# Forward pass of stacked RWKV, attention, gMLP and convolution layers

A Trainium2 kernel in Tile, and a series of changes to it. Each change is traced through the code, then its result is given.

The kernel runs two A layers (RWKV pairs, attention, gMLP, gated FFN) and two B layers (attention with sink and bias, convolution, two FFNs, a gated projection) on 256 tokens. `wload` brings weights in by DMA and splits each into an F32R high and low part; `mm3` adds three products into a PSUM bank of the mm or, in `fmulti`, the aux tag. Side work such as `attention_b`, `conv` and `norm` is written as generators; `Order` advances them between projections, and its times fix only the order in which the code emits instructions. PSUM is shared by the tags mm, aux and rec, SBUF by tags with fixed `bufs`. Semaphores follow from the tracked tile accesses, and a tile waits at its first write for a free slot of its tag.

## The inputs

The reference program's inputs, by name, type and shape:

~~~text
x: float32 [1, 256, 1024]
c: float32 [1, 1024]
w_ada: float32 [2, 1024, 6144]
b_ada: float32 [2, 6144]
norm_mix: float32 [2, 1024]
w_in: float32 [2, 1024, 7424]
rwkv_mu: float32 [2, 1792]
rwkv_w0: float32 [2, 512]
rwkv_w_up: float32 [2, 64, 512]
rwkv_a0: float32 [2, 512]
rwkv_a_up: float32 [2, 64, 512]
rwkv_g_up: float32 [2, 128, 512]
rwkv_k_k: float32 [2, 512]
rwkv_k_a: float32 [2, 512]
rwkv_r_k: float32 [2, 8, 64]
rwkv_gn_w: float32 [2, 512]
rwkv_gn_b: float32 [2, 512]
gmlp_ln_g: float32 [2, 512]
gmlp_ln_b: float32 [2, 512]
gmlp_w_s: float32 [2, 8, 128, 128]
gmlp_b_s: float32 [2, 8, 128]
w_branch: float32 [2, 3, 512, 1024]
w_out: float32 [2, 1024, 1024]
norm_ffn: float32 [2, 1024]
ffn_w_up: float32 [2, 1024, 5632]
ffn_conv_w: float32 [2, 3, 2816]
ffn_conv_b: float32 [2, 2816]
ffn_w_down: float32 [2, 2816, 1024]
norm_final: float32 [1024]
p_2: float32 [2, 1, 256, 256]
rel_bias_2: float32 [32, 8]
norm_ffn1_2: float32 [2, 1024]
w_ffn1_in_2: float32 [2, 1024, 5632]
w_ffn1_out_2: float32 [2, 2816, 1024]
norm_mix_2: float32 [2, 1024]
w_in_2: float32 [2, 1024, 3840]
q_norm_2: float32 [2, 64]
k_norm_2: float32 [2, 64]
sink_2: float32 [2, 8]
conv_w_2: float32 [2, 31, 512]
conv_b_2: float32 [2, 512]
conv_ln_g_2: float32 [2, 512]
conv_ln_b_2: float32 [2, 512]
w_attn_out_2: float32 [2, 512, 1024]
w_conv_out_2: float32 [2, 512, 1024]
w_o_2: float32 [2, 1024, 1024]
norm_ffn2_2: float32 [2, 1024]
w_ffn2_in_2: float32 [2, 1024, 5632]
w_ffn2_out_2: float32 [2, 2816, 1024]
norm_pe_2: float32 [2, 1024]
w_pe_gate_2: float32 [2, 1024, 1024]
w_pe_proj_2: float32 [2, 256, 1024]
~~~

## The kernel

This version passes the check below. Parts that the changes do not touch are left out, as marked.

~~~python
from contextlib import ExitStack
import math
import numpy as np
import concourse.bass as bass
import concourse.tile as tile
from concourse import mybir
F32 = mybir.dt.float32
F32R = mybir.dt.float32r
AF = mybir.ActivationFunctionType
ALU = mybir.AluOpType
AX = mybir.AxisListType
PSUM = bass.MemoryType.PSUM
DRAM = bass.MemoryType.DRAM
MUL, ADD, SUB, MAX = ALU.mult, ALU.add, ALU.subtract, ALU.max
S = 256
D = 1024
NF = 22
DEPTH = 2
NT = 511
C1 = -0.5 * math.exp(-0.5)
ADA_EVERY = 0.65
PTAPS = 8
PBANKS = (4, 2, 2)
PACE = 0.8
VA = {}
VB = {}
def _cols(table, spec):
    at = 0
    for name, n in spec:
        table[name] = at
        at += n
    return at
NVA = _cols(VA, [("norm_mix", 8), ("norm_ffn", 8), ("mu", 14), ("w0", 4), ("a0", 4), ("k_k", 4), ("k_a", 4),
                 ("r_k", 4), ("gn_w", 4), ("gn_b", 4), ("cw0", 22), ("cw1", 22), ("cw2", 22), ("cb", 22), ("ada", 48), ("ln_g", 4), ("ln_b", 4)])
NVB = _cols(VB, [("norm_ffn1", 8), ("norm_mix", 8), ("norm_ffn2", 8), ("norm_pe", 8), ("qn", 4), ("kn", 1),
                 ("cw", 124), ("cb", 4), ("lg", 4), ("lb", 4)])
CA = {}
NCA = _cols(CA, [("ident", 128), ("blk", 128), ("blk2", 2), ("smask", 128), ("lev", 384), ("eye", 64), ("scan", 256),
                 ("cos", 256), ("sin", 256), ("lnc", 384), ("causal", 128)])
class K:
    def __init__(self, tc, ctx, ins):
        self.tc, self.nc, self.ins = tc, tc.nc, ins
        E = ctx.enter_context
        self.const = E(tc.tile_pool(name="const", bufs=1))
        self.xp = E(tc.tile_pool(name="xp", bufs=9))
        self.hp = E(tc.tile_pool(name="hp", bufs=17))
        self.wk = E(tc.tile_pool(name="wk", bufs=5))
        self.pm = E(tc.tile_pool(name="pm", bufs=PBANKS[0], space=PSUM))
        self.pa = E(tc.tile_pool(name="pa", bufs=PBANKS[1], space=PSUM))
        self.pr = E(tc.tile_pool(name="pr", bufs=PBANKS[2], space=PSUM))
        self.dr = E(tc.tile_pool(name="dr", bufs=1, space=DRAM))
        self.n = 0
        self.bg = []
        self.due = 0.0
        self.wps = []
        self.turn = {"raw": 0, "split": 0}
        nc = self.nc
        self.ones = self.const.tile([128, 128], F32, name="ones")
        nc.vector.memset(self.ones, 1.0 / D)
        self.cols = {}
        self.ca = self.const.tile([128, NCA], F32, name="ca")
    def load_ident(self):
        self.nc.sync.dma_start(self.ca[:, :128], self.ins["ca"][:, :128])
    def load_consts(self):
        m = CA["cos"]
        self.nc.sync.dma_start(self.ca[:, 128:m], self.ins["ca"][:, 128:m])
        self.nc.sync.dma_start(self.ca[:, m:], self.ins["ca"][:, m:])
    def c(self, name, n):
        return self.ca[:, CA[name]:CA[name] + n]
    def k(self, value):
        if value not in self.cols:
            t = self.const.tile([128, 1], F32, name=f"k{len(self.cols)}")
            self.nc.vector.memset(t, value)
            self.cols[value] = t
        return self.cols[value]
    def nm(self, p="t"):
        self.n += 1
        return f"{p}{self.n}"
    def x1(self):
        return self.xp.tile([128, S], F32, tag="x", name=self.nm("x"))
    def tmp(self, n=512):
        if n <= S:
            return self.wk.tile([128, S], F32, tag="t1", name=self.nm("t"), bufs=8)[:, :n]
        return self.wk.tile([128, 512], F32, tag="t2", name=self.nm("t"), bufs=4)[:, :n]
    def h1(self):
        return self.hp.tile([128, S], F32, tag="h", name=self.nm("h"))
    def ps(self):
        return self.pm.tile([128, 512], F32, tag="mm", name=self.nm("ps"))
    def rec(self):
        return self.pr.tile([128, 512], F32, tag="rec", name=self.nm("rec"))
    def aux(self):
        return self.pa.tile([128, 512], F32, tag="aux", name=self.nm("aux"))
    def ring(self, kind):
        pools = [(p, n) for p, nr, ns in self.wps for n in [nr if kind == "raw" else ns] if n]
        order = [(p, n) for r in range(max(n for _, n in pools)) for p, n in pools if r < n]
        i = self.turn[kind]
        self.turn[kind] += 1
        return order[i % len(order)]
    def wload(self, src, n):
        nc = self.nc
        step = 1024 if n % 1024 == 0 else 768
        parts = []
        for a in range(0, n, step):
            m = min(n - a, step)
            p, b = self.ring("raw")
            raw = p.tile([128, 1024], F32, tag="raw", bufs=b, name=self.nm("raw"))
            nc.sync.dma_start(raw[:, :m], src[:, a:a + m])
            p, b = self.ring("split")
            hi = p.tile([128, 1024], F32R, tag="hi", bufs=b, name=self.nm("hi"))
            lo = p.tile([128, 1024], F32R, tag="lo", bufs=b, name=self.nm("lo"))
            nc.scalar.copy(hi[:, :m], raw[:, :m])
            nc.vector.tensor_tensor(lo[:, :m], raw[:, :m], hi[:, :m], SUB)
            parts.append((hi, lo))
        self.tick()
        def get(c, w=128):
            i, o = c // step, c % step
            return parts[i][0][:, o:o + w], parts[i][1][:, o:o + w]
        return get
    def tick(self, step=ADA_EVERY):
        self.due += step
        while self.due >= 1:
            self.due -= 1
            if self.bg:
                self.bg.pop(0)()
    def weights(self, pool, raw, split):
        self.wps.append((pool, raw, split))
    def mm3(self, ps, w, x, first, last):
        mm = self.nc.tensor.matmul
        mm(ps, w[0], x[0], start=first, stop=False)
        mm(ps, w[0], x[1], start=False, stop=False)
        mm(ps, w[1], x[0], start=False, stop=last)
    def fpair(self, w, x, kt, cols, ps=None):
        ps = self.ps() if ps is None else ps
        for i, c in enumerate(cols):
            for k in range(kt):
                self.mm3(ps[:, i * S:(i + 1) * S], w(c + k * 128), x[k], k == 0, k == kt - 1)
        return ps
    def fmulti(self, ws, x, kt, cols):
        ps = [[self.ps()[:, :S], self.aux()[:, :S]] for _ in ws]
        for k in range(kt):
            for w, p in zip(ws, ps):
                for i, c in enumerate(cols):
                    self.mm3(p[i], w(c + k * 128), x[k], k == 0, k == kt - 1)
        return ps
# ... lines 145 to 154 left out
    def split(self, src, scale=None, pool=None, tag="h", **kw):
        nc = self.nc
        pool = pool or self.hp
        h = pool.tile([128, S], F32R, tag=tag, name=self.nm("h"), **kw)
        l = pool.tile([128, S], F32R, tag=tag, name=self.nm("l"), **kw)
        if scale is None:
            nc.scalar.copy(h, src)
            nc.vector.tensor_tensor(l, src, h, SUB)
        else:
            nc.scalar.activation(h, src, AF.Copy, scale=scale)
            nc.vector.scalar_tensor_tensor(l, src, scale, h, MUL, SUB)
        return h, l
# ... lines 167 to 187 left out
    def rms(self, x, spread=True, tail=False, both=False):
        r = self.inv_rms(self.mean_sq(x, None, tail))
        b = self.spread(r, spread)
        return (r, b) if both else b
    def inv_rms(self, ms):
        nc = self.nc
        r = self.wk.tile([128, 4], F32, tag="st", name=self.nm("rc"), bufs=4)[:, :2]
        nc.scalar.activation(r, ms, AF.Sqrt, bias=self.k(1e-6))
        nc.vector.reciprocal(r, r)
        return r
    def spread(self, r, copy=True):
# ... lines 199 to 204 left out
        o = self.wk.tile([128, S], F32, tag="rstd", name=self.nm("r"), bufs=2)
        nc.scalar.copy(o, ps[:, :S])
        return o
    def headsum(self, sq, n, ps=None):
        nc = self.nc
        ps = self.aux() if ps is None else ps
        for i in range(n):
            for t in range(2):
                o = (i * 2 + t) * 2
                nc.tensor.matmul(ps[:, o:o + 2], sq[:, i * S + t * 128:i * S + t * 128 + 128], self.c("blk2", 2), start=True, stop=True)
        return ps[:, :n * 4]
    def headback(self, r, i, ps):
        nc = self.nc
        for t in range(2):
            o = (i * 2 + t) * 2
            nc.tensor.matmul(ps[:, t * 128:t * 128 + 128], r[:, o * 64:o * 64 + 128], self.c("ident", 128), start=True, stop=True)
    def headrstd(self, sq, n, scale, eps, ps=None):
# ... lines 222 to 224 left out
        v = self.wk.tile([128, 20], F32, tag="hr", name=self.nm("hv"), bufs=8)[:, :m]
        nc.vector.tensor_scalar(v, ps, scale, eps, MUL, ADD)
        r = self.wk.tile([128, 20], F32, tag="hr", name=self.nm("hr"), bufs=8)[:, :m]
        nc.scalar.sqrt(r, v)
        nc.vector.reciprocal(r, r)
        u = self.wk.tile([128, 20], F32, tag="hr", name=self.nm("hu"), bufs=8)[:, :m]
# ... lines 231 to 233 left out
        w = self.tmp(m * 64)
        nc.vector.tensor_tensor(v3(w, m), r.unsqueeze(2).to_broadcast([128, m, 64]), u.unsqueeze(2).to_broadcast([128, m, 64]), MUL)
        return w
class Order:
    def __init__(self):
        self.now = 0.0
        self.live = []
        self.done = set()
    def add(self, name, gen, delay=0.5):
        self.live.append([self.now + delay, len(self.live), name, gen])
    def _step(self, e):
        try:
            e[0] = max(e[0], self.now - 2.0) + PACE * next(e[3])
        except StopIteration:
            self.live.remove(e)
            self.done.add(e[2])
    def advance(self, dt):
        self.now += dt
        while self.live:
            e = min(self.live, key=lambda q: q[0])
            if e[0] > self.now:
                break
            self._step(e)
    def finish(self, *names):
        while not all(n in self.done for n in names):
            e = min(self.live, key=lambda q: q[0])
            self.now = max(self.now, e[0])
            self._step(e)
def v3(t, a):
    return t.rearrange("p (a b) -> p a b", a=a)
def ada_task(G, l, f, mods, cact):
    def run():
        nc = G.nc
        p, b = G.ring("raw")
        raw = p.tile([128, D], F32, tag="raw", bufs=b, name=G.nm("raw"))
        nc.sync.dma_start(raw, G.ins["w_ada"][l, f // 2, :, (f % 2) * D:(f % 2) * D + D])
        nc.vector.scalar_tensor_tensor(raw, raw, 1.0, cact, MUL, MUL, accum_out=mods[f // 8][:, f % 8:f % 8 + 1])
    return run
class LayerA:
    def __init__(self, G, l, pool, cact, first=None, late=None):
        nc = G.nc
        self.G, self.l = G, l
        self.pool = p = pool
        self.vec = p.tile([128, NVA], F32, tag="vec", name=G.nm("vec"))
        nc.sync.dma_start(self.vec, G.ins["va"][l])
        self.mods = [p.tile([128, 8], F32, tag=f"mod{i}", name=G.nm("mod")) for i in range(6)]
        self.lora = p.tile([128, 512], F32, tag="lora", name=G.nm("lora"), bufs=1)
        self.gup = p.tile([128, 512], F32, tag="gup", name=G.nm("gup"), bufs=1)
        if first is None:
            self.load_small()
        else:
            for n, j in enumerate((0, 4, 1, 5, 2, 6, 3, 7)):
                if n == 6:
                    late()
                raw = first.tile([128, 2, D], F32, tag="ada", bufs=8, name=G.nm("raw"))
                nc.sync.dma_start(raw, v3(G.ins["w_ada"][l, j], 2))
                for h in range(2):
                    f = 2 * j + h
                    nc.vector.scalar_tensor_tensor(raw[:, h, :], raw[:, h, :], 1.0, cact, MUL, MUL, accum_out=self.mods[f // 8][:, f % 8:f % 8 + 1])
        G.bg += [ada_task(G, l, f, self.mods, cact) for f in range(0 if first is None else 16, 48)]
    def load_small(self):
        G = self.G
        G.nc.sync.dma_start(self.lora, G.ins["lora"][self.l])
        G.nc.sync.dma_start(self.gup, G.ins["g_up"][self.l])
    def col(self, name, i=0):
        return self.vec[:, VA[name] + i:VA[name] + i + 1]
    def cols(self, name, n):
        return self.vec[:, VA[name]:VA[name] + n]
def mod_cols(G, L, i, norm):
    nc = G.nc
    sh = L.pool.tile([128, 8], F32, tag=f"sh{i}", name=G.nm("sh"))
    a = L.pool.tile([128, 8], F32, tag=f"am{i}", name=G.nm("am"))
    at = VA["ada"] + 24 * i
    for k in range(0, 8, 2):
        c = slice(k, k + 2)
        nc.vector.tensor_tensor(sh[:, c], L.mods[3 * i][:, c], L.vec[:, at + k:at + k + 2], ADD)
        nc.vector.tensor_tensor(a[:, c], L.mods[3 * i + 1][:, c], L.vec[:, at + 8 + k:at + 10 + k], ADD)
        nc.vector.scalar_tensor_tensor(a[:, c], a[:, c], 1.0, L.vec[:, VA[norm] + k:VA[norm] + k + 2], ADD, MUL)
    return a, sh
def gate_cols(G, L, i, factor):
    nc = G.nc
    g = L.pool.tile([128, 8], F32, tag=f"gt{i}", name=G.nm("gt"))
    nc.vector.tensor_tensor(g, L.mods[3 * i + 2], L.vec[:, VA["ada"] + 24 * i + 16:VA["ada"] + 24 * i + 24], ADD)
    if factor != 1.0:
        nc.vector.tensor_scalar(g, g, factor, None, MUL)
    return g
def modulated(G, x, a, sh):
    nc = G.nc
    r = G.rms(x, False, True)
    out = []
    for k in range(8):
        t = G.tmp(S)
        nc.vector.tensor_tensor(t, x[k], r, MUL)
        nc.scalar.activation(t, t, AF.Identity, scale=a[:, k:k + 1], bias=sh[:, k:k + 1])
        out.append(G.split(t))
    return out
def halves(ps):
    return ps if isinstance(ps, list) else [ps[:, :S], ps[:, S:]]
def shifted(G, L, ps, ids, mp, tag, bufs):
    nc = G.nc
    z = mp.tile([128, 2, S], F32, tag=tag, name=G.nm("z"), bufs=bufs)
    for i, f in enumerate(ids):
        p = halves(ps)[i]
        nc.scalar.activation(z[:, i, :], p, AF.Copy, scale=L.omm[:, f:f + 1])
        nc.vector.scalar_tensor_tensor(z[:, i, 1:], p[:, :S - 1], L.col("mu", f), z[:, i, 1:], MUL, ADD)
    return z
BUFS = dict(P=1, iP=1, kkn=1, kp=1, BK=1, AR=2, bv=2, uv=8, SA=1, SR=2, BT=2, AT=2, Q=4, R=2, X=2, Y=2, W=2, ST=3, y=2)
def rwkv_pair(G, L, mp, p, zk, zr, zv, zwa, tw, sg, out, O):
# ... lines 342 to 350 left out
    def big(tag, shape):
        return mp.tile([128] + shape, F32, tag=tag, name=G.nm(tag), bufs=BUFS[tag])
    def ch(t):
        return t.rearrange("p (c j) -> p c j", j=64)
# ... lines 355 to 377 left out
    rin = G.wk.tile([128, 20], F32, tag="hr", name=G.nm("rin"), bufs=8)[:, :4]
# ... lines 379 to 395 left out
    BK = big("BK", [2, 4, 64])
# ... lines 397 to 399 left out
    AR = big("AR", [4, 2, 64])
# ... lines 401 to 403 left out
    Pe = G.wk.tile([128, 4], F32, tag="Pe", name=G.nm("Pe"), bufs=2)
# ... lines 405 to 414 left out
    UV = [big("uv", [128]) for _ in range(4)]
# ... lines 416 to 422 left out
    def stack(c):
        return BK[:, c // 2, 2 * (c % 2):2 * (c % 2) + 2, :]
    SA, SR = big("SA", [2, 4, 64]), big("SR", [2, 4, 64])
# ... lines 426 to 434 left out
    BT = big("BT", [4, 128])
# ... lines 436 to 440 left out
    WV = big("W", [2, 128])
# ... lines 442 to 449 left out
    AT = big("AT", [4, 64])
# ... lines 451 to 453 left out
    def lev(m):
        return G.ca[:, CA["lev"] + 64 * m:CA["lev"] + 64 * m + 64].unsqueeze(1).to_broadcast([128, 4, 64])
    yield 0.6
    Q = big("Q", [4, 64])
    tt(Q, AT, lev(0), MUL)
    tt(Q, Q, G.c("eye", 64).unsqueeze(1).to_broadcast([128, 4, 64]), ADD)
    for m in range(1, 6):
        yield 0.7
        R = big("R", [4, 64])
        nc.vector.transpose(R.rearrange("p a b -> p (a b)"), Q.rearrange("p a b -> p (a b)"))
        X = big("X", [4, 64])
# ... lines 465 to 471 left out
        Y = big("Y", [S])
# ... lines 473 to 481 left out
        Q = nQ
# ... lines 483 to 486 left out
    ST = None
    for c in range(4):
        bu = 64 if c % 2 == 0 else 0
        U = UV[c]
# ... lines 491 to 527 left out
        if c < 3:
            ST = nST
# ... lines 530 to 546 left out
    o = mp.tile([128, S], F32, tag="yr", name=G.nm("yr"), bufs=4)
    stt(o, y, L.col("gn_b", p), ps[:, :S], ADD, MUL)
    out[p] = o
def rope(G, mp, ps):
    nc = G.nc
    tt = nc.vector.tensor_tensor
    rot = G.tmp()
    for q, s in ((0, 32), (32, 0), (64, 96), (96, 64)):
        nc.scalar.copy(rot[q:q + 32, :], ps[s:s + 32, :])
    qk = mp.tile([128, 512], F32, tag="qk", name=G.nm("qk"), bufs=2)
    tt(v3(qk, 2), v3(ps, 2), G.c("cos", S).unsqueeze(1).to_broadcast([128, 2, S]), MUL)
    tt(v3(rot, 2), v3(rot, 2), G.c("sin", S).unsqueeze(1).to_broadcast([128, 2, S]), MUL)
    tt(qk, qk, rot, ADD)
    return qk
def attention_a(G, mp, qk, V, pair, out):
    nc = G.nc
    mm = nc.tensor.matmul
    tt = nc.vector.tensor_tensor
    ident = G.c("ident", 128)
    scs, pts = [], []
    parts = ((0, 0, 128), (1, 128, 384))
    for hh in range(2):
        bs = 64 * hh
        sp = G.aux()
        mm(sp[:, 0:128], qk[bs:bs + 64, 0:128], qk[bs:bs + 64, 256:384], start=True, stop=True)
        mm(sp[:, 128:384], qk[bs:bs + 64, 128:256], qk[bs:bs + 64, 256:512], start=True, stop=True)
        yield 0.7
        sc = G.tmp(384)
        nc.vector.scalar_tensor_tensor(sc, sp[:, :384], 0.125, G.c("lnc", 384), MUL, ADD)
        st = G.wk.tile([128, 4], F32, tag="st", name=G.nm("st"), bufs=4)
        for q, a, b in parts:
            nc.vector.tensor_reduce(st[:, q:q + 1], sc[:, a:b], AX.X, MAX, negate=True)
            nc.scalar.activation(sc[:, a:b], sc[:, a:b], AF.Exp, bias=st[:, q:q + 1], accum_out=st[:, 2 + q:3 + q])
        scs.append((sc, st))
    yield 1.8
    for sc, st in scs:
        nc.vector.reciprocal(st[:, 2:4], st[:, 2:4])
        for q, a, b in parts:
            nc.scalar.activation(sc[:, a:b], sc[:, a:b], AF.Copy, scale=st[:, 2 + q:3 + q])
    yield 1.0
    for sc, st in scs:
        tp = G.aux()
        for q in range(3):
            nc.tensor.transpose(tp[:, q * 128:q * 128 + 128], sc[:, q * 128:q * 128 + 128], ident)
        yield 0.5
        pt = G.tmp(384)
        nc.scalar.copy(pt, tp[:, :384])
        pts.append(pt)
    yield 0.6
    po = G.aux()
    for hh in range(2):
        bs = 64 * hh
        h = 2 * pair + hh
        pt = pts[hh]
        v0, v1 = V[0][:, h * 64:h * 64 + 64], V[1][:, h * 64:h * 64 + 64]
        mm(po[bs:bs + 64, 0:128], v0, pt[:, 0:128], start=True, stop=True)
        mm(po[bs:bs + 64, 128:256], v0, pt[:, 128:256], start=True, stop=False)
        mm(po[bs:bs + 64, 128:256], v1, pt[:, 256:384], start=False, stop=True)
    yield 0.6
    out[pair] = G.split(po[:, :S], pool=mp, tag="ys", bufs=9)
def mix_a(G, L, x, l, mp, pre, dbg=None):
    nc = G.nc
# ... lines 609 to 615 left out
    L.omm = L.pool.tile([128, 14], F32, tag="omm", name=G.nm("omm"))
    nc.vector.tensor_scalar(L.omm, L.cols("mu", 14), -1.0, 1.0, MUL, ADD)
    L.half = L.pool.tile([128, 16], F32, tag="halfc", name=G.nm("halfc"))
# ... lines 619 to 623 left out
    L.lnb = L.pool.tile([128, 4], F32, tag="lnb", name=G.nm("lnb"))
    nc.vector.tensor_scalar(L.lnb, L.cols("ln_b", 4), float(D), None, MUL)
    L.rkblk = []
    for p in range(4):
        t = mp.tile([128, 128], F32, tag=f"rkb{p}", name=G.nm("rkb"))
        nc.vector.tensor_scalar(t, G.c("blk", 128), 64.0, L.col("r_k", p), MUL, MUL)
        L.rkblk.append(t)
    def pair(i):
        return G.fpair(G.wload(w_in[l, i], 2048), h, 8, (0, 1024))
    O = Order()
    cost = 5.2
    first = G.fmulti(pre or [G.wload(w_in[l, i], 2048) for i in (12, 6)], h, 8, (0, 1024))
    zg = shifted(G, L, first[0], (12, 13), mp, "zg", 1)
    zwa, zgg = zg[:, 0, :], zg[:, 1, :]
    tw = zwa
# ... lines 639 to 641 left out
    nc.vector.tensor_scalar(sg, sg, 0.5, 0.5, MUL, ADD)
    yr, ya, yg = [None] * 4, [None] * 4, [None] * 4
    zkr, zv = {}, {}
    V = [mp.tile([128, 512], F32, tag="V", name=G.nm("V"), bufs=2) for _ in range(2)]
    gv = []
    gu = []
    def z_kr(p):
        zkr[p] = shifted(G, L, pair(6 + p) if p else first[1], (4 + p, p), mp, "zkr", 3)
        O.advance(cost)
    def z_v(j):
        z = shifted(G, L, first[2] if j == 0 and len(first) > 2 else pair(10 + j), (8 + 2 * j, 9 + 2 * j), mp, "zv", 1)
        zv[2 * j], zv[2 * j + 1] = z[:, 0, :], z[:, 1, :]
        O.advance(cost)
    def start(p):
        O.add(f"r{p}", rwkv_pair(G, L, mp, p, zkr[p][:, 0, :], zkr[p][:, 1, :], zv[p], zwa, tw, sg, yr, O), 1.0)
    def values(i):
        w = G.wload(w_in[l, 4 + i], 2048)
        for t in range(2):
            ps = G.tpair(w, h, t)
            nc.scalar.copy(V[t][:, i * 256:i * 256 + 256], ps[:, :256])
            O.advance(cost / 2)
    def heads(i):
        qk = rope(G, mp, pair(i))
        O.add(f"a{i}", attention_a(G, mp, qk, V, i, ya), 2.5)
        O.advance(cost)
    def gmlp_v():
        gv.extend(mp.tile([128, 512], F32, tag="V", name=G.nm("gv"), bufs=2) for _ in range(2))
        for i in range(2):
            w = G.wload(w_in[l, 15 + i], 2048)
            for t in range(2):
                ps = G.tpair(w, h, t)
                act(gv[t][:, i * 256:i * 256 + 256], ps[:, :256], AF.Gelu_apprx_tanh)
                O.advance(cost / 2)
    def gmlp_u(i):
        u = mp.tile([128, 2, S], F32, tag="qk", name=G.nm("gu"), bufs=2)
        act(u, v3(pair(13 + i), 2), AF.Gelu_apprx_tanh)
        gu.append(u)
        O.advance(cost)
# ... lines 680 to 690 left out
    def gmlp_norm(t):
        st = G.wk.tile([128, 6], F32, tag="bn", name=G.nm("bn"), bufs=2)
        nc.vector.bn_stats(st, gv[t])
        ag = G.wk.tile([128, 4], F32, tag="ag", name=G.nm("ag"), bufs=2)
# ... lines 695 to 713 left out
    def gates(n):
        out = []
        for dp in range(4):
            g = mp.tile([128, 512], F32, tag="gate", name=G.nm("gate"), bufs=4)
# ... lines 718 to 721 left out
    def branch(n, y, gate):
        for dp in range(4):
# ... lines 724 to 726 left out
            if merged[dp] is None:
                merged[dp] = mp.tile([128, 512], F32, tag="mg", name=G.nm("mg"), bufs=4)
# ... lines 729 to 743 left out
    ws = mp.tile([128, 8, 128], F32, tag="ws", name=G.nm("ws"), bufs=1)
    nc.sync.dma_start(ws, G.ins["w_s"][l])
    bsp = mp.tile([128, 4, 128], F32, tag="bsp", name=G.nm("bsp"), bufs=1)
# ... lines 747 to 788 left out
def down(G, s, w_out, evac):
    out = []
    for d in range(8):
        ps = G.ps()
        for c in range(2):
            w = G.wload(w_out[d, c], 11 * 128)
            for k in range(11):
                G.mm3(ps[:, :S], w(k * 128), s[c * 11 + k], c + k == 0, c == 1 and k == 10)
        o = G.x1()
        evac(d, o, ps[:, :S])
        out.append(o)
    return out
def ffn_a(G, L, x, l, mp):
    nc = G.nc
    stt = nc.vector.scalar_tensor_tensor
    am, sh = mod_cols(G, L, 1, "norm_ffn")
    h = modulated(G, x, am, sh)
    s = []
    first = G.fmulti([G.wload(G.ins["ffn_up"][l, f], 2048) for f in range(2)], h, 8, (0, 1024))
    for f in range(NF):
        ps = first[f] if f < 2 else G.fpair(G.wload(G.ins["ffn_up"][l, f], 2048), h, 8, (0, 1024))
        a, g = halves(ps)
        t = G.tmp(S)
        nc.scalar.activation(t, a, AF.Identity, scale=L.col("cw2", f), bias=L.col("cb", f))
        stt(t[:, 1:], a[:, :S - 1], L.col("cw1", f), t[:, 1:], MUL, ADD)
        stt(t[:, 2:], a[:, :S - 2], L.col("cw0", f), t[:, 2:], MUL, ADD)
        nc.scalar.activation(t, t, AF.Gelu_apprx_tanh)
        nc.vector.tensor_tensor(t, t, g, MUL)
        s.append(G.split(t, pool=mp, tag="s", bufs=46))
    gt = gate_cols(G, L, 1, 1.0)
    return down(G, s, G.ins["ffn_down"][l], lambda d, o, ps: stt(o, ps, gt[:, d:d + 1], x[d], MUL, ADD))
class LayerB:
    def __init__(self, G, l, pool):
        nc = G.nc
        self.vec = pool.tile([128, NVB], F32, tag="vecb", name=G.nm("vec"))
        nc.sync.dma_start(self.vec, G.ins["vb"][l])
        self.sink = pool.tile([128, 8], F32, tag="sink", name=G.nm("sink"))
        nc.sync.dma_start(self.sink, G.ins["sink"][l].to_broadcast([128, 8]))
    def col(self, name, i=0):
        return self.vec[:, VB[name] + i:VB[name] + i + 1]
def norm_b(G, L, x, norm):
    xs = [G.split(x[k], L.col(norm, k)) for k in range(8)]
    return xs, G.rms(x)
def ffn_b(G, xs, r, x, w_in, w_out, mp):
    nc = G.nc
    rb = r.unsqueeze(1).to_broadcast([128, 2, S])
    s = []
    for f in range(NF):
        ps = G.fpair(G.wload(w_in[f], 2048), xs, 8, (0, 1024))
        gu = G.tmp()
        nc.vector.tensor_tensor(v3(gu, 2), v3(ps, 2), rb, MUL)
        sg = G.tmp(S)
        nc.scalar.activation(sg, gu[:, :S], AF.Silu)
        nc.vector.tensor_tensor(sg, sg, gu[:, S:], MUL)
        s.append(G.split(sg, pool=mp, tag="s", bufs=46))
    return down(G, s, w_out, lambda d, o, ps: nc.vector.scalar_tensor_tensor(o, ps, 0.5, x[d], MUL, ADD))
def bias_rows(G, pool):
    nc = G.nc
    oh = pool.tile([33, 512], F32, tag="oh", name="onehot")
    nc.sync.dma_start(oh, G.ins["onehot"])
    rel = pool.tile([33, 8], F32, tag="rel", name="rel")
    nc.vector.memset(rel, -1e9)
    nc.sync.dma_start(rel[0:32, :], G.ins["rel_bias"])
    sk = G.dr.tile([8, 128, 512], F32, name="skew")
    ps = G.aux()
    nc.tensor.matmul(ps[0:8, :], rel, oh, start=True, stop=True)
    t = pool.tile([8, 512], F32, tag="ohb", name="ohb")
    nc.scalar.copy(t, ps[0:8, :])
    nc.sync.dma_start(sk, t.unsqueeze(1).to_broadcast([8, 128, 512]))
    return sk
def bias_table(G, pool, sk):
    bias = pool.tile([128, 8, 2, 256], F32, tag="bias", name="bias")
    for q in range(2):
        src = bass.AP(tensor=sk.tensor, offset=sk.offset + 127 + (128 if q == 0 else 0), ap=[[511, 128], [128 * 512, 8], [1, 256]])
        G.nc.sync.dma_start(bias[:, :, q, :], src)
    return bias
def attention_b(G, mp, qn, kn, V, bias, sink, j, out):
    nc = G.nc
    mm = nc.tensor.matmul
    tt = nc.vector.tensor_tensor
    act = nc.scalar.activation
    ident = G.c("ident", 128)
    scs, pts = [], []
    for kv in range(2):
        bs = 64 * kv
        h = 4 * kv + j
        sp = G.aux()
        for q in range(2):
            mm(sp[:, q * S:(q + 1) * S], qn[bs:bs + 64, q * 128:q * 128 + 128], kn[bs:bs + 64, :], start=True, stop=True)
        yield 0.6
        sc = mp.tile([128, 512], F32, tag="sc", name=G.nm("sc"), bufs=4)
        nc.vector.scalar_tensor_tensor(sc, sp, 0.125, bias[:, h, :, :].rearrange("p a b -> p (a b)"), MUL, ADD)
        st = G.wk.tile([128, 8], F32, tag="stb", name=G.nm("st"), bufs=4)
        nc.vector.tensor_reduce(st[:, 0:2], v3(sc, 2), AX.X, MAX)
        nc.vector.tensor_scalar(st[:, 0:2], st[:, 0:2], sink[:, h:h + 1], -1.0, MAX, MUL)
        for q in range(2):
            act(sc[:, q * S:(q + 1) * S], sc[:, q * S:(q + 1) * S], AF.Exp, bias=st[:, q:q + 1], accum_out=st[:, 2 + q:3 + q])
        act(st[:, 4:6], st[:, 0:2], AF.Exp, bias=sink[:, h:h + 1])
        scs.append((sc, st))
    yield 2.5
    for sc, st in scs:
        tt(st[:, 2:4], st[:, 2:4], st[:, 4:6], ADD)
        nc.vector.reciprocal(st[:, 2:4], st[:, 2:4])
        for q in range(2):
            act(sc[:, q * S:(q + 1) * S], sc[:, q * S:(q + 1) * S], AF.Copy, scale=st[:, 2 + q:3 + q])
    yield 1.5
    for sc, st in scs:
        tp = G.aux()
        for q in range(2):
            for t in range(2):
                nc.tensor.transpose(tp[:, t * S + q * 128:t * S + q * 128 + 128], sc[:, q * S + t * 128:q * S + t * 128 + 128], ident)
        yield 0.5
        pt = mp.tile([128, 512], F32, tag="pt", name=G.nm("pt"), bufs=2)
        nc.scalar.copy(pt, tp)
        pts.append(pt)
    yield 0.8
    po = G.aux()
    for kv in range(2):
        bs = 64 * kv
        for t in range(2):
            mm(po[bs:bs + 64, :S], V[t][:, bs:bs + 64], pts[kv][:, t * S:(t + 1) * S], start=t == 0, stop=t == 1)
    yield 0.9
    out[j] = G.split(po[:, :S], pool=mp, tag="ysb", bufs=16)
def mix_b(G, L, x, l, mp, bias, dbg=None):
    nc = G.nc
    mm = nc.tensor.matmul
    tt = nc.vector.tensor_tensor
    stt = nc.vector.scalar_tensor_tensor
    act = nc.scalar.activation
    ident = G.c("ident", 128)
    O = Order()
    cost = 5.2
    xs = [G.split(x[k], L.col("norm_mix", k)) for k in range(8)]
    rc, r = G.rms(x, both=True)
    rb = r.unsqueeze(1).to_broadcast([128, 2, S])
    cwh = L.pool.tile([128, 124], F32, tag="cwh", name=G.nm("cwh"))
    nc.vector.tensor_scalar(cwh, L.vec[:, VB["cw"]:VB["cw"] + 124], 0.5, None, MUL)
    lh = L.pool.tile([128, 8], F32, tag="lh", name=G.nm("lh"))
    nc.vector.tensor_scalar(lh, L.vec[:, VB["lg"]:VB["lg"] + 8], 0.5, None, MUL)
    def pair(i):
        return G.fpair(G.wload(G.ins["w_in_2"][l, i], 2048), xs, 8, (0, 1024))
    r4 = mp.tile([128, 8], F32, tag="r4", name=G.nm("r4"))
    nc.vector.tensor_copy(v3(r4[:, 0:4], 2), rc.unsqueeze(2).to_broadcast([128, 2, 2]))
    tt(r4[:, 4:8], r4[:, 0:4], r4[:, 0:4], MUL)
    def headnorm(sq, n):
# ... lines 934 to 936 left out
        v, w, u = (G.wk.tile([128, 20], F32, tag="hr", name=G.nm("hv"), bufs=8)[:, :m] for _ in range(3))
# ... lines 938 to 950 left out
    V = []
    ya = [None] * 4
    def heads():
        for t in range(2):
            ps = G.aux()
            nc.tensor.transpose(ps[:, :128], qs[2][:, 1, t * 128:t * 128 + 128], ident)
            v = mp.tile([128, 128], F32, tag="Vb", name=G.nm("V"), bufs=2)
            act(v, ps[:, :128], AF.Copy, scale=rc[:, t:t + 1])
            V.append(v)
        for i in (2, 0, 1):
            n = 2 if i < 2 else 1
            sq = G.tmp(n * S)
            nc.scalar.square(sq, qs[i][:, :n, :].rearrange("p a b -> p (a b)"))
            yield 1.0
            w = yield from headnorm(sq, n)
            yield 0.6
            ps = G.aux()
            for m in range(n):
                G.headback(w, m, ps[:, m * S:(m + 1) * S])
            yield 0.8
            for m in range(n):
                stt(qs[i][:, m, :], qs[i][:, m, :], L.col("qn", 2 * i + m) if i < 2 else L.col("kn"), ps[:, m * S:(m + 1) * S], MUL, MUL)
            if i < 2:
                for j in (2 * i, 2 * i + 1):
                    O.add(f"h{j}", attention_b(G, mp, qs[j // 2][:, j % 2, :], qs[2][:, 0, :], V, bias, L.sink, j, ya), 0.6 + 4.0 * (j % 2))
    for i in (2, 0, 1):
        q = mp.tile([128, 2, S], F32, tag="q", name=G.nm("q"), bufs=3)
        nc.scalar.copy(q.rearrange("p a b -> p (a b)"), pair(i))
        qs.append(q)
        O.advance(cost)
    qs = qs[1:] + qs[:1]
    O.add("q", heads(), 0.5)
    cy = [None] * 4
    pmu = []
    def conv(i, t):
        act(t[:, S:], t[:, S:], AF.Tanh, scale=0.5)
        cp = mp.tile([128, S + 30], F32, tag="cp", name=G.nm("cp"), bufs=3)
# ... lines 988 to 990 left out
        stt(cp[:, 15:S + 15], t[:, S:], 1.0, t[:, :S], ADD, MUL)
        dg = []
        yield 1.0
        ps = G.aux()
        for jj in range(PTAPS):
            d = mp.tile([128, 128], F32, tag="dg", name=G.nm("dg"), bufs=4)
            act(d, ident, AF.Copy, scale=cwh[:, jj * 4 + i:jj * 4 + i + 1])
            mm(ps[:, :S], d, cp[:, jj:jj + S], start=jj == 0, stop=jj == PTAPS - 1)
        yield 0.5 * PTAPS
        y = mp.tile([128, S], F32, tag="cy", name=G.nm("cy"), bufs=4)
        act(y, ps[:, :S], AF.Identity, bias=L.col("cb", i))
        for jj in range(PTAPS, 31):
            stt(y, cp[:, jj:jj + S], cwh[:, jj * 4 + i:jj * 4 + i + 1], y, MUL, ADD)
            yield 0.6
        cy[i] = y
    for i in range(4):
        t = mp.tile([128, 512], F32, tag="cvg", name=G.nm("t"), bufs=1)
        tt(v3(t, 2), v3(pair(3 + i), 2), rb, MUL)
        O.add(f"c{i}", conv(i, t), 0.6)
        O.advance(cost)
    gates = []
    for dp in range(8):
        g = mp.tile([128, 512], F32, tag="gateb", name=G.nm("gate"), bufs=8)
        tt(v3(g, 2), v3(pair(7 + dp), 2), rb, MUL)
        act(g, g, AF.Tanh, scale=0.5)
        gates.append(g)
        O.advance(cost)
    yc = [None] * 4
    def norm():
        ps = G.aux()
        for i in range(4):
            mm(ps[:, :S], G.ones, cy[i], start=i == 0, stop=i == 3)
        yield 0.6
        for i in range(4):
            stt(cy[i], ps[:, :S], -2.0, cy[i], MUL, ADD)
        ps = G.aux()
        for i in range(4):
            sq = G.tmp(S)
            nc.scalar.square(sq, cy[i])
            mm(ps[:, :S], G.ones, sq, start=i == 0, stop=i == 3)
        yield 2.0
        rs = mp.tile([128, S], F32, tag="crs", name=G.nm("crs"), bufs=1)
        act(rs, ps[:, :S], AF.Sqrt, scale=2.0, bias=G.k(1e-5))
        yield 0.5
        nc.vector.reciprocal(rs, rs)
        for i in range(4):
            stt(cy[i], cy[i], lh[:, i:i + 1], rs, MUL, MUL)
            th = G.tmp(S)
            act(th, cy[i], AF.Tanh, bias=lh[:, 4 + i:5 + i])
            act(cy[i], cy[i], AF.Identity, bias=lh[:, 4 + i:5 + i])
            yield 0.6
            stt(cy[i], th, 1.0, cy[i], ADD, MUL)
            yc[i] = G.split(cy[i], pool=mp, tag="ysb", bufs=16)
# ... lines 1044 to 1060 left out
    for dp in range(4):
        w = G.wload(G.ins["w_o"][l, dp], 2048)
        for i in range(2):
            ps = G.ps()
            G.fpair(w, ms, 8, (1024 * i,), ps)
            o = G.x1()
            stt(o, ps[:, :S], 0.5, x[2 * dp + i], MUL, ADD)
            out.append(o)
    if dbg:
        dbg(locals())
    return out
def pe_b(G, L, x, l, mp, last):
    nc = G.nc
    tt = nc.vector.tensor_tensor
    stt = nc.vector.scalar_tensor_tensor
    xs = [G.split(x[k], L.col("norm_pe", k)) for k in range(8)]
    r = G.rms(x)
    rb = r.unsqueeze(1).to_broadcast([128, 2, S])
    pt = mp.tile([128, 2, S], F32, tag="pT", name=G.nm("pT"), bufs=1)
    nc.sync.dma_start(pt, G.ins["pT"][l])
    pp = [G.split(pt[:, i, :], pool=mp, tag="pp", bufs=4) for i in range(2)]
    wp = G.wload(G.ins["w_proj"][l], 2048)
    pj = []
    for dp in range(4):
        ps = G.fpair(wp, pp, 2, (dp * 512, dp * 512 + 256))
        t = mp.tile([128, 512], F32, tag="pj", name=G.nm("pj"), bufs=4)
        nc.scalar.copy(t, ps)
        pj.append(t)
    out = []
    for dp in range(4):
        ps = G.fpair(G.wload(G.ins["w_gate"][l, dp], 2048), xs, 8, (0, 1024))
        g = G.tmp()
        tt(v3(g, 2), v3(ps, 2), rb, MUL)
        nc.scalar.activation(g, g, AF.Tanh, scale=0.5)
        stt(g, g, 1.0, pj[dp], ADD, MUL)
        for i in range(2):
            o = G.x1()
            stt(o, g[:, i * S:(i + 1) * S], 0.5, x[2 * dp + i], MUL, ADD)
            if last:
                nc.sync.dma_start(G.outs["out"][:, 2 * dp + i, :], o)
            out.append(o)
    return out
def build(tc, ins, outs, stages="AB", depth=DEPTH, dbg=None):
    with ExitStack() as ctx:
        G = K(tc, ctx, ins)
        G.outs = outs
        nc = G.nc
        G.weights(ctx.enter_context(tc.tile_pool(name="wpa", bufs=1)), 3, 4)
        x = []
        G.load_ident()
        LB = nf = sk = pre = None
        def load_x():
            for k in range(8):
                t = G.x1()
                nc.sync.dma_start(t, ins["x"][:, k, :])
                x.append(t)
        if "A" in stages:
            with tc.tile_pool(name="la", bufs=2) as lp, tc.tile_pool(name="lc", bufs=1) as lc:
                cact = lc.tile([128, D], F32, name="cact")
                pre = []
                def load_w(i):
                    pre.append(G.wload(ins["w_in"][0, i], 2048))
                with tc.tile_pool(name="st", bufs=1) as sp:
                    G.weights(sp, 3, 2)
                    crow = sp.tile([1, D], F32, name="crow")
# ... lines 1126 to 1134 left out
                    L = [LayerA(G, 0, lp, cact, sp, lambda: load_w(10))]
                    G.wps.pop()
                L[0].load_small()
                G.load_consts()
                for l in range(depth):
                    with tc.tile_pool(name=f"ma{l}", bufs=1) as mp:
                        x = mix_a(G, L[l], x, l, mp, pre, dbg)
                        pre = None
                    with tc.tile_pool(name=f"fa{l}", bufs=1) as mp, tc.tile_pool(name=f"wxa{l}", bufs=1) as wx:
                        G.weights(wx, 3, 3)
                        if l + 1 < depth:
                            L.append(LayerA(G, l + 1, lp, cact))
                        if l == 0:
                            sk = bias_rows(G, mp)
                            LB = LayerB(G, 0, G.const)
                            nf = G.const.tile([128, 16], F32, name="nf")
                            nc.sync.dma_start(nf[:, :8], ins["norm_final"])
                            nc.vector.tensor_tensor(nf[:, 8:], nf[:, :8], LB.vec[:, VB["norm_ffn1"]:VB["norm_ffn1"] + 8], MUL)
                        x = ffn_a(G, L[l], x, l, mp)
                        G.wps.pop()
        else:
            load_x()
            G.load_consts()
            with tc.tile_pool(name="la", bufs=1) as lp:
                sk = bias_rows(G, lp)
            LB = LayerB(G, 0, G.const)
        if "B" not in stages:
            r = G.rms(x)
            for k in range(8):
                nc.vector.scalar_tensor_tensor(x[k], x[k], nf[:, k:k + 1], r, MUL, MUL)
                nc.sync.dma_start(outs["out"][:, k, :], x[k])
            return
        lp = ctx.enter_context(tc.tile_pool(name="lb", bufs=1))
        G.weights(ctx.enter_context(tc.tile_pool(name="wpb", bufs=1)), 3, 2)
        for l in range(depth):
            if l:
                LB = LayerB(G, l, lp)
            LB.pool = lp
            with tc.tile_pool(name=f"fb1{l}", bufs=1) as mp:
                if l == 0 and "A" in stages:
# ... lines 1175 to 1177 left out
                    t = G.wk.tile([128, 4], F32, tag="st", name=G.nm("rc"), bufs=4)
# ... lines 1179 to 1184 left out
                    for k in range(8):
                        nc.vector.scalar_tensor_tensor(x[k], x[k], nf[:, k:k + 1], b1, MUL, MUL)
                else:
                    xs, r = norm_b(G, LB, x, "norm_ffn1")
                if l == 0:
                    bias = bias_table(G, lp, sk)
                x = ffn_b(G, xs, r, x, ins["ffn1_in"][l], ins["ffn1_out"][l], mp)
            with tc.tile_pool(name=f"mb{l}", bufs=1) as mp:
                x = mix_b(G, LB, x, l, mp, bias, dbg)
            with tc.tile_pool(name=f"fb2{l}", bufs=1) as mp:
                xs, r = norm_b(G, LB, x, "norm_ffn2")
                x = ffn_b(G, xs, r, x, ins["ffn2_in"][l], ins["ffn2_out"][l], mp)
            with tc.tile_pool(name=f"pe{l}", bufs=1) as mp:
                x = pe_b(G, LB, x, l, mp, l == depth - 1)
def _feat(v):
    v = np.asarray(v)
    return np.swapaxes(v.reshape(v.shape[:-1] + (-1, 128)), -1, -2)
def _tok(x):
    return np.ascontiguousarray(x.T.reshape(-1, 128, x.shape[0]).transpose(1, 0, 2))
def _tiles(w):
    L, k, f = w.shape
    return w.reshape(L, k // 128, 128, f // 128, 128).transpose(0, 3, 2, 1, 4)
def _pairs(t):
    L, n, _, kt, _ = t.shape
    return np.ascontiguousarray(t.reshape(L, n // 2, 2, 128, kt, 128).transpose(0, 1, 3, 2, 4, 5)).reshape(L, n // 2, 128, -1)
def _down(w):
    L = w.shape[0]
    return np.ascontiguousarray(w.reshape(L, 2, 11, 128, 8, 128).transpose(0, 4, 1, 3, 2, 5)).reshape(L, 8, 2, 128, 1408)
def _up(w):
    t = _tiles(w)
    t = np.stack([t[:, :NF], t[:, NF:]], axis=2)
    return np.ascontiguousarray(t.transpose(0, 1, 3, 2, 4, 5)).reshape(w.shape[0], NF, 128, 2048)
def _consts():
    c = np.zeros((128, NCA), np.float32)
    def put(name, v):
        c[:, CA[name]:CA[name] + v.shape[1]] = v
# ... lines 1221 to 1255 left out
def arrays(**i):
    i = {k: np.asarray(v) for k, v in i.items()}
    L = DEPTH
# ... lines 1259 to 1269 left out
    def tm(a):
        return i["w_in"][:, :, a:a + 256].reshape(L, 8, 128, 256).transpose(0, 2, 1, 3).reshape(L, 128, 2048)
# ... lines 1272 to 1306 left out
def kernel(**inputs):
# ... lines 1308 to 1311 left out
    ins = {k[3:]: nc.dram_tensor(k, v.shape, mybir.dt.from_np(v.dtype), kind="ExternalInput").ap() for k, v in host.items()}
    out = nc.dram_tensor("out_0", (128, 8, S), F32, kind="ExternalOutput").ap()
# ... lines 1314 to 1319 left out
~~~

## The check

Each version is built for the chip and then run in the instruction-level simulator with its race detector on. The run must end, and the outputs must be finite and agree with the reference within bounds. A version can fail by a data race (a PSUM bank conflict among them), a semaphore race, a deadlock, NaN or inf, wrong values, a read of memory that it has not written, or a refusal by the build. The simulator fills memory that was never written with NaN and refuses most reads of bytes that still belong to an earlier tile. Tile gives a tile its slot at its first write; tiles of one tag take their slots in the order in which the code first writes them, while other ready work may be reordered; a deadlock over slots is found when the kernel is built.

## Change 1, to the kernel above

This one passes the check and is taken as given; a later change starts from it.

~~~diff
--- before.py
+++ after.py
@@ -21,7 +21,7 @@
 ADA_EVERY = 0.65
 PTAPS = 8
 PBANKS = (4, 2, 2)
-PACE = 0.8
+PACE = 1.3
 VA = {}
 VB = {}
 def _cols(table, spec):
@@ -1017,13 +1017,13 @@
         O.advance(cost)
     yc = [None] * 4
     def norm():
-        ps = G.aux()
+        ps = G.rec()
         for i in range(4):
             mm(ps[:, :S], G.ones, cy[i], start=i == 0, stop=i == 3)
         yield 0.6
         for i in range(4):
             stt(cy[i], ps[:, :S], -2.0, cy[i], MUL, ADD)
-        ps = G.aux()
+        ps = G.rec()
         for i in range(4):
             sq = G.tmp(S)
             nc.scalar.square(sq, cy[i])
~~~

## Change 2, to the kernel above

~~~diff
--- before.py
+++ after.py
@@ -21,7 +21,7 @@
 ADA_EVERY = 0.65
 PTAPS = 8
 PBANKS = (4, 2, 2)
-PACE = 0.8
+PACE = 0.15
 VA = {}
 VB = {}
 def _cols(table, spec):
~~~

The change lowers PACE from 0.8 to 0.15, so each generator in Order advances through its yields in less scheduled time while the delays given to O.add stay the same. Two things are to be checked: whether each attention_b head writes both its pt tiles before another head claims one of the two slots, and whether the rwkv_pair tiles still get their BUFS slots in order.

`heads` yields 1.0, 0.6 and 0.8 in each of three passes, 7.2 in its printed lines and 1.08 at pace 0.15. Its first step starts from `self.now - 2.0`, so one `advance` gives it 2.0 and leaves 0.92, or 6.1 unscaled, for the three `headnorm` calls. If those fit, passes i = 0 and i = 1 share one `O.now`: h0 and h2 both start at now + 0.6 with equal yields, and `min` takes them in turn. h1 and h3 stand at 4.6, behind h0's po at 4.25.

The pt order is h0, h2, h0, h2. The first two copies fill both pt slots, and the second tp of h0 and of h2 fill both aux slots. h0's second pt needs a slot that only po's matmuls give back. h0's po needs an aux slot. Those are held by h0's second tp, whose copy writes the waiting pt, and by h2's, whose pt queues behind it. The circle is closed.

The BUFS tags belong to pool `ma{l}` and have no part in it; the build ends in a deadlock on pt and aux.

Verdict: it deadlocks.

Result: the version deadlocked.

~~~text
DeadlockException: Deadlock detected!
Tile cwh4250_23775 (needed by I-23776, InstTensorScalarPtr from kernel.py::925) is waiting for a slot of tag 'cwh' of pool 'lb' (bufs=1); all of that tag's slots are held by cwh3018_16472.
Tile lh4251_23777 (needed by I-23778, InstTensorScalarPtr from kernel.py::927) is waiting for a slot of tag 'lh' of pool 'lb' (bufs=1); all of that tag's slots are held by lh3019_16474.
Tile pt3126_17051 (needed by I-17052, InstTensorCopy from kernel.py::902) is waiting for a slot of tag 'pt' of pool 'mb0' (bufs=2); all of that tag's slots are held by pt3122_17036, pt3124_17043.
Tile aux3128_17056 (needed by I-17057, InstMatmult from kernel.py::909) is waiting for a slot of tag 'aux' of pool 'pa' (bufs=2); all of that tag's slots are held by aux3123_17038, aux3125_17045.
[cut]
~~~

## Change 3, on top of change 1

This one passes the check and is taken as given; later changes start from it.

~~~diff
--- before.py
+++ after.py
@@ -21,7 +21,7 @@
 ADA_EVERY = 0.65
 PTAPS = 8
 PBANKS = (4, 2, 2)
-PACE = 1.3
+PACE = (0.5, 1.0)
 VA = {}
 VB = {}
 def _cols(table, spec):
@@ -235,7 +235,8 @@
         nc.vector.tensor_tensor(v3(w, m), r.unsqueeze(2).to_broadcast([128, m, 64]), u.unsqueeze(2).to_broadcast([128, m, 64]), MUL)
         return w
 class Order:
-    def __init__(self):
+    def __init__(self, pace):
+        self.pace = pace
         self.now = 0.0
         self.live = []
         self.done = set()
@@ -243,7 +244,7 @@
         self.live.append([self.now + delay, len(self.live), name, gen])
     def _step(self, e):
         try:
-            e[0] = max(e[0], self.now - 2.0) + PACE * next(e[3])
+            e[0] = max(e[0], self.now - 2.0) + self.pace * next(e[3])
         except StopIteration:
             self.live.remove(e)
             self.done.add(e[2])
@@ -558,10 +559,11 @@
     tt(v3(rot, 2), v3(rot, 2), G.c("sin", S).unsqueeze(1).to_broadcast([128, 2, S]), MUL)
     tt(qk, qk, rot, ADD)
     return qk
-def attention_a(G, mp, qk, V, pair, out):
+def attention_a(G, mp, qk, V, pair, out, O):
+    while pair >= 2 and f"t{pair - 2}" not in O.done:
+        yield 0.5
     nc = G.nc
     mm = nc.tensor.matmul
-    tt = nc.vector.tensor_tensor
     ident = G.c("ident", 128)
     scs, pts = [], []
     parts = ((0, 0, 128), (1, 128, 384))
@@ -592,6 +594,7 @@
         pt = G.tmp(384)
         nc.scalar.copy(pt, tp[:, :384])
         pts.append(pt)
+    O.done.add(f"t{pair}")
     yield 0.6
     po = G.aux()
     for hh in range(2):
@@ -630,7 +633,7 @@
         L.rkblk.append(t)
     def pair(i):
         return G.fpair(G.wload(w_in[l, i], 2048), h, 8, (0, 1024))
-    O = Order()
+    O = Order(PACE[0])
     cost = 5.2
     first = G.fmulti(pre or [G.wload(w_in[l, i], 2048) for i in (12, 6)], h, 8, (0, 1024))
     zg = shifted(G, L, first[0], (12, 13), mp, "zg", 1)
@@ -662,7 +665,7 @@
             O.advance(cost / 2)
     def heads(i):
         qk = rope(G, mp, pair(i))
-        O.add(f"a{i}", attention_a(G, mp, qk, V, i, ya), 2.5)
+        O.add(f"a{i}", attention_a(G, mp, qk, V, i, ya, O), 2.5)
         O.advance(cost)
     def gmlp_v():
         gv.extend(mp.tile([128, 512], F32, tag="V", name=G.nm("gv"), bufs=2) for _ in range(2))
@@ -862,7 +865,9 @@
         src = bass.AP(tensor=sk.tensor, offset=sk.offset + 127 + (128 if q == 0 else 0), ap=[[511, 128], [128 * 512, 8], [1, 256]])
         G.nc.sync.dma_start(bias[:, :, q, :], src)
     return bias
-def attention_b(G, mp, qn, kn, V, bias, sink, j, out):
+def attention_b(G, mp, qn, kn, V, bias, sink, j, out, O):
+    while j >= 2 and f"t{j - 2}" not in O.done:
+        yield 0.5
     nc = G.nc
     mm = nc.tensor.matmul
     tt = nc.vector.tensor_tensor
@@ -901,6 +906,7 @@
         pt = mp.tile([128, 512], F32, tag="pt", name=G.nm("pt"), bufs=2)
         nc.scalar.copy(pt, tp)
         pts.append(pt)
+    O.done.add(f"t{j}")
     yield 0.8
     po = G.aux()
     for kv in range(2):
@@ -916,7 +922,7 @@
     stt = nc.vector.scalar_tensor_tensor
     act = nc.scalar.activation
     ident = G.c("ident", 128)
-    O = Order()
+    O = Order(PACE[1])
     cost = 5.2
     xs = [G.split(x[k], L.col("norm_mix", k)) for k in range(8)]
     rc, r = G.rms(x, both=True)
@@ -972,7 +978,7 @@
                 stt(qs[i][:, m, :], qs[i][:, m, :], L.col("qn", 2 * i + m) if i < 2 else L.col("kn"), ps[:, m * S:(m + 1) * S], MUL, MUL)
             if i < 2:
                 for j in (2 * i, 2 * i + 1):
-                    O.add(f"h{j}", attention_b(G, mp, qs[j // 2][:, j % 2, :], qs[2][:, 0, :], V, bias, L.sink, j, ya), 0.6 + 4.0 * (j % 2))
+                    O.add(f"h{j}", attention_b(G, mp, qs[j // 2][:, j % 2, :], qs[2][:, 0, :], V, bias, L.sink, j, ya, O), 0.6 + 4.0 * (j % 2))
     for i in (2, 0, 1):
         q = mp.tile([128, 2, S], F32, tag="q", name=G.nm("q"), bufs=3)
         nc.scalar.copy(q.rearrange("p a b -> p (a b)"), pair(i))
@@ -991,7 +997,7 @@
         stt(cp[:, 15:S + 15], t[:, S:], 1.0, t[:, :S], ADD, MUL)
         dg = []
         yield 1.0
-        ps = G.aux()
+        ps = G.rec()
         for jj in range(PTAPS):
             d = mp.tile([128, 128], F32, tag="dg", name=G.nm("dg"), bufs=4)
             act(d, ident, AF.Copy, scale=cwh[:, jj * 4 + i:jj * 4 + i + 1])
~~~

## Change 4, on top of change 3

~~~diff
--- before.py
+++ after.py
@@ -997,7 +997,7 @@
         stt(cp[:, 15:S + 15], t[:, S:], 1.0, t[:, :S], ADD, MUL)
         dg = []
         yield 1.0
-        ps = G.rec()
+        ps = G.aux()
         for jj in range(PTAPS):
             d = mp.tile([128, 128], F32, tag="dg", name=G.nm("dg"), bufs=4)
             act(d, ident, AF.Copy, scale=cwh[:, jj * 4 + i:jj * 4 + i + 1])
@@ -1023,13 +1023,13 @@
         O.advance(cost)
     yc = [None] * 4
     def norm():
-        ps = G.rec()
+        ps = G.aux()
         for i in range(4):
             mm(ps[:, :S], G.ones, cy[i], start=i == 0, stop=i == 3)
         yield 0.6
         for i in range(4):
             stt(cy[i], ps[:, :S], -2.0, cy[i], MUL, ADD)
-        ps = G.rec()
+        ps = G.aux()
         for i in range(4):
             sq = G.tmp(S)
             nc.scalar.square(sq, cy[i])
~~~

The change moves the PSUM tile of conv and both PSUM tiles of norm in mix_b from rec back to aux, keeping the paces and the attention guards. Two things are to be checked: whether conv's aux tile, held across its yield, is released without needing a later aux tile, and whether each head's po gets an aux slot while other heads' tp tiles wait for pt.

`conv` fills its aux tile with eight matmuls and holds it over `yield 0.5 * PTAPS`. The reader `act(y, ps[:, :S], AF.Identity, bias=L.col("cb", i))` needs a cy slot only, four for four blocks, and no aux tile emitted later feeds it. norm's tiles end in `stt` on cy in place and in the Sqrt into crs. All three release without another aux tile.

A tp can be held, because `nc.scalar.copy(pt, tp)` needs one of two pt slots, which only po's matmuls return. Count from the `O.now` at which h0 and h1 are added, with pace 1.0 and the floor `self.now - 2.0`. h0 sets t0 at 10.9 and emits po at 14.4; h1 emits its first tp at 15.1 and its po at 19.6. h2 waits for t0, so its first tp comes no earlier than 20.3. If h2 opens at 10.9, its po is at 24.8 and h3's first tp at 25.5; if h2 and h3 start after both marks, they repeat the times of h0 and h1.

No later head's tp stands in front of a po. h2's sp tiles drain into the sc slots of h0, whose transposes were emitted before t0.

Verdict: it passes the check.

Result: the version passed the check.

## Change 5, on top of change 3

~~~diff
--- before.py
+++ after.py
@@ -21,7 +21,7 @@
 ADA_EVERY = 0.65
 PTAPS = 8
 PBANKS = (4, 2, 2)
-PACE = (0.5, 1.0)
+PACE = (0.4, 1.4)
 VA = {}
 VB = {}
 def _cols(table, spec):
@@ -1023,13 +1023,13 @@
         O.advance(cost)
     yc = [None] * 4
     def norm():
-        ps = G.rec()
+        ps = G.aux()
         for i in range(4):
             mm(ps[:, :S], G.ones, cy[i], start=i == 0, stop=i == 3)
         yield 0.6
         for i in range(4):
             stt(cy[i], ps[:, :S], -2.0, cy[i], MUL, ADD)
-        ps = G.rec()
+        ps = G.aux()
         for i in range(4):
             sq = G.tmp(S)
             nc.scalar.square(sq, cy[i])
~~~

The change sets the paces to 0.4 in mix_a and 1.4 in mix_b and moves norm's two PSUM tiles from rec to aux, leaving conv on rec. Two things are to be checked: whether the attention_b heads, at pace 1.4, claim the pt and aux slots in an order without a cycle, and whether norm's aux tiles are released without depending on aux tiles queued behind them.

A tp leaves aux by a copy into one of two pt slots, and po's matmuls give these back. Count from the `O.now` at which h0 and h1 are added, with pace 1.4 and the floor `self.now - 2.0`. h0 emits its second pt and t0 at 15.0 and its po at 16.12; h1 emits its first tp at 15.7, its first pt and second tp at 19.5. One tp stands in front of h0's po, so it holds one aux slot and po takes the other, which frees pt for h1.

h2 opens after t0, behind both tp of h0. Of the four sc slots, h0's two return with those transposes, so h2's sp tiles drain. h1's po comes at 21.32, and h2's first tp no earlier than 26.1. h3 waits for t1 at 20.2, so its first tp comes no earlier than 31.3; if h2 opens at 15.0, its po is at 31.72, again with one tp in front of it. No cycle forms.

norm's first tile takes four matmuls on cy, which come from conv's rec tiles, and four `stt` on cy in place free it. The second takes four squares from t1, with eight slots, and the Sqrt into crs frees it. Neither release needs a later aux tile.

Verdict: it passes the check.

Result: the version passed the check.
